# A change to a kernel

A Trainium2 kernel in raw Bass for eight cores. Each change is traced through the code before it is run; then its result is given, and at the end why.

## The inputs

From the reference program:

~~~python
D_MODEL = 1024
BATCH = 1
SEQ = 1024
DEPTH = 1
FOURIER_GROUPS = 8
FOURIER_GROUP_DIM = 128
FOURIER_WIDTH = FOURIER_GROUPS * FOURIER_GROUP_DIM
ATTN_HEAD_DIM = 64
N_HEADS = D_MODEL // (2 * ATTN_HEAD_DIM)
QK_WIDTH = N_HEADS * 2 * ATTN_HEAD_DIM
V_WIDTH = N_HEADS * 2 * ATTN_HEAD_DIM
IN_WIDTH = FOURIER_WIDTH + 2 * QK_WIDTH + V_WIDTH
N_BRANCHES = 2
D_FF = ((-(-8 * D_MODEL // 3) + 255) // 256) * 256
PLE_DIM = 256
Q_BLOCK = 128
RMS_EPS = 1e-6
kernel_name = "hybrid_fnet_diffattn_encoder_block"
_drawn_inputs = setup_inputs
def setup_inputs(seed: int = 0) -> dict:
    key = jax.random.key(seed)
    ks = jax.random.split(key, 24)
    f32 = jnp.float32
    def w(k, shape, fan_in):
        return jax.random.normal(k, shape, f32) * (fan_in ** -0.5)
    def gain(k, shape):
        return 1.0 + 0.02 * jax.random.normal(k, shape, f32)
    L = DEPTH
    return {
        "x": jax.random.normal(ks[0], (BATCH, SEQ, D_MODEL), f32),
        "p": jax.random.normal(ks[1], (DEPTH, BATCH, SEQ, PLE_DIM), f32),
        "g_mix": gain(ks[2], (L, D_MODEL)),
        "w_in": w(ks[3], (L, D_MODEL, IN_WIDTH), D_MODEL),
        "lambda_q1": 0.1 * jax.random.normal(ks[4], (L, ATTN_HEAD_DIM), f32),
        "lambda_k1": 0.1 * jax.random.normal(ks[5], (L, ATTN_HEAD_DIM), f32),
        "lambda_q2": 0.1 * jax.random.normal(ks[6], (L, ATTN_HEAD_DIM), f32),
        "lambda_k2": 0.1 * jax.random.normal(ks[7], (L, ATTN_HEAD_DIM), f32),
        "g_subln": gain(ks[8], (L, 2 * ATTN_HEAD_DIM)),
        "w_fourier_out": w(ks[9], (L, FOURIER_WIDTH, D_MODEL), FOURIER_WIDTH),
        "w_attn_out": w(ks[10], (L, V_WIDTH, D_MODEL), V_WIDTH),
        "w_branch_gate": w(ks[11], (L, D_MODEL, N_BRANCHES * D_MODEL), D_MODEL),
        "b_branch_gate": 0.02 * jax.random.normal(ks[12], (L, N_BRANCHES * D_MODEL), f32),
        "w_o": w(ks[13], (L, D_MODEL, D_MODEL), D_MODEL),
        "g_ffn": gain(ks[14], (L, D_MODEL)),
        "w_ffn_gate": w(ks[15], (L, D_MODEL, D_FF), D_MODEL),
        "w_ffn_up": w(ks[16], (L, D_MODEL, D_FF), D_MODEL),
        "w_ffn_down": w(ks[17], (L, D_FF, D_MODEL), D_FF),
        "g_ple": gain(ks[18], (L, D_MODEL)),
        "w_ple_gate": w(ks[19], (L, D_MODEL, D_MODEL), D_MODEL),
        "w_ple_proj": w(ks[20], (L, PLE_DIM, D_MODEL), PLE_DIM),
        "g_final": gain(ks[21], (D_MODEL,)),
    }
def setup_inputs(seed=0):
    import zlib
    import numpy as np
    out = dict(_drawn_inputs(seed))
    spreads = {}
    factors = {'g_mix': 3.477,
     'lambda_k1': 4.497,
     'lambda_q2': 4.742,
     'g_subln': 6.993,
     'b_branch_gate': 8.0,
     'g_ffn': 4.655,
     'g_ple': 8.0,
     'g_final': 2.75}
    for name, (base, spread) in spreads.items():
        noise = np.random.default_rng([zlib.crc32(name.encode()), seed]).standard_normal(out[name].shape)
        drawn = base * np.exp(spread * noise) if base else spread * noise
        out[name] = __import__('jax').numpy.asarray(drawn.astype(out[name].dtype))
    for name, factor in factors.items():
        out[name] = (out[name] * factor).astype(out[name].dtype)
    return out
~~~

## The kernel

This version passes the check below. Parts that the changes do not touch are left out, as marked.

~~~python
from contextlib import ExitStack
import concourse.bass as bass
from concourse import mybir
F32 = mybir.dt.float32
F32R = mybir.dt.float32r
ALU = mybir.AluOpType
ACT = mybir.ActivationFunctionType
CORES = 8
P = 128
SEQ = 1024
D = 1024
KT = D // P
TT = SEQ // P
HALF = 512
MIRROR = P // 2
GROUPS = 8
HEADS = 8
HD = 64
PAIRS = HEADS // 2
D_FF = 2816
PLE = 256
EPS = 1e-6
LAMBDA_INIT = 0.8 - 0.6
NJ = -(-D_FF // HALF)
FF_WIDTH = [min(HALF, D_FF - HALF * j) for j in range(NJ)]
CHUNK = 1024
RAW_SLOTS = 10
HI_SLOTS = 6
POOL_EVERY = 5
SCORE_SLOTS = 2
MORE_SLOTS = 6
def column_chunks(name, c0, width=HALF):
    per = CHUNK // width
    return [(name, per * q, per, c0, width) for q in range(KT // per)]
def row_chunks(name, first, count):
    return [(name, r, 1, 0, D) for r in range(first, first + count)]
def parts(kind):
    return 4 if kind in "VAO" else 2
def step_weights(s):
    kind, c = s[:2]
# ... lines 41 to 51 left out
    elif kind in ("FG", "FU"):
        chunks = column_chunks({"FG": "w_ffn_gate", "FU": "w_ffn_up"}[kind], HALF * c, FF_WIDTH[c])
    elif kind in COLUMNS:
# ... lines 55 to 60 left out
COLUMNS = {"Q": ("w_in", D), "U": ("w_in", 0), "G": ("w_branch_gate", 0), "F": ("w_fourier_out", 0),
           "A": ("w_attn_out", 0), "O": ("w_o", 0), "PG": ("w_ple_gate", 0)}
BESIDE_NORM = (("K", 0, 0), ("K", 1, 0))
ORDER = {
# ... lines 65 to 72 left out
ORDER = {engine: [(step[:-1], int(step[-1])) for step in steps.split()] for engine, steps in ORDER.items()}
XS_SLOTS = 3
X_IN_CHUNK = (6, 7, 8, 9)
def schedule():
    def unit(kind, c):
        return [(kind, c, n) for n in range(parts(kind))]
# ... lines 79 to 101 left out
SCHEDULE = schedule()
STREAM = []
FIRST, COUNT = {}, {}
for _s in list(BESIDE_NORM) + SCHEDULE:
    FIRST[_s], COUNT[_s] = len(STREAM), len(step_weights(_s))
    STREAM += step_weights(_s)
N_CHUNKS = len(STREAM)
MERGES = {("A", 0, 3): 0, ("A", 1, 3): 1}
MAKES_CHUNKS = {_s: _after[0][-1] != "T" and _after[0] not in ("CH", "OS", "ON")
                and _after not in MERGES and _second not in MERGES
                for _s, _after, _second in zip(SCHEDULE, SCHEDULE[1:] + [("end",)], SCHEDULE[2:] + [("end",)] * 2)}
WIDER = FIRST["V", PAIRS - 1, 0] + RAW_SLOTS
TURN = {}
for _s in list(BESIDE_NORM) + SCHEDULE:
    if _s[0] in "KV":
        TURN[_s] = len(TURN)
    elif _s[0] in "QUGFO" and _s[2] == 0:
        TURN[_s[:2]] = len(TURN)
GATES = {("G", 1, 0): 0, ("F", 0, 0): 1, ("A", 1, 1): 2, ("G", 3, 1): 3}
T_AT = {s: n for n, s in enumerate(s for s in SCHEDULE if s[0] == "T")}
K_AT = {s: n for n, s in enumerate(s for s in TURN if s[0] == "K")}
ST_AT = {s: n for n, s in enumerate(s for s in SCHEDULE if s[0] in ("oT", "mT", "x1T", "pT", "gT", "x2T"))}
ST_BANK = {"oT": (2, 3), "mT": (2, 3), "x1T": (0, 1), "pT": (4,), "gT": (6, 7) * 3, "x2T": (6, 7)}
def used_up():
    done, count = {}, 0
    for s in list(BESIDE_NORM) + SCHEDULE:
        if s[0] in "KV" or s[:2] == ("D", NJ - 1):
            count += COUNT[(*s[:2], 0)] if s[2] == (3 if s[0] == "V" else 1) else 0
        else:
            count += COUNT[s]
        done[s] = count
    return done
USED = used_up()
def slot(j):
    if j < WIDER:
        return (j - WIDER) % RAW_SLOTS
    return (j - WIDER + RAW_SLOTS) % (RAW_SLOTS + MORE_SLOTS)
def slot_loads(j):
    return sum(slot(i) == slot(j) for i in range(j + 1))
def on_pool(j):
    return j < len(BESIDE_NORM) or FIRST["Q", 0, 0] <= j < FIRST["PP", 0, 0] and j % POOL_EVERY == POOL_EVERY - 1
def lo_count(j, pool):
    return sum(on_pool(i) == pool for i in range(j + 1))
def tiles(ap):
    return ap.rearrange("p (f c) -> p f c", c=P)
def encoder_layer(nc, x, p, stream, g_mix, lambda_q1, lambda_k1, lambda_q2, lambda_k2, g_subln,
                  b_branch_gate, g_ffn, g_ple, g_final, ident_in, chan_in, pos_in, mask_in,
                  distance_in, q_scale_in, out):
    ctx = ExitStack()
    with ctx:
        arena_bytes = 212736
        ctx.enter_context(nc.sbuf_tensor("arena", [P, arena_bytes // 4], F32))
        base = 16512
        def place(name, at, shape, dt=F32):
            size = 4
            for n in shape[1:]:
                size *= n
            assert at % 32 == 0 and at + size <= arena_bytes, (name, at, size)
            return nc.alloc_sbuf_tensor_at(name, shape, dt, offset=base + at)
        def sem(name):
            return ctx.enter_context(nc.semaphore(name))
        K = 1024
        h_hi = place("h_hi", 0, [P, TT, KT, P], F32R)
        h_lo = place("h_lo", 32 * K, [P, TT, KT, P], F32R)
        HI, RAW = 64 * K, (64 + 4 * HI_SLOTS) * K
        w_hi_buf = [place(f"w_hi{r}", HI + 4 * K * r, [P, CHUNK], F32R) for r in range(HI_SLOTS)]
        raw_at = [RAW + 4 * K * r for r in range(RAW_SLOTS)] + [n * K for n in (184, 188, 8, 12, 16, 20)]
        w_raw = [place(f"w_raw{r}", at, [P, CHUNK]) for r, at in enumerate(raw_at)]
        w_lo_buf = [place(f"w_lo{r}", at, [P, CHUNK], F32R) for r, at in enumerate(raw_at)]
# ... lines 171 to 218 left out
        def column(name, n):
            used[0] += 32 * (-(-n // 8))
            return place(name, used[0] - 32 * (-(-n // 8)), [P, n])
# ... lines 222 to 227 left out
        r_mean, r_rstd = column("r_mean", 4), column("r_rstd", 4)
        r_sum, shifted = column("r_sum", 1), column("shifted", TT + HEADS + 3)
        neg_half, eps_col = column("neg_half", 1), column("eps_col", 1)
        x_own = place("x_own", 128 * K, [P, D])
        gain_ffn = place("gain_ffn", 132 * K, [P, D])
        gain_ple = place("gain_ple", 136 * K, [P, D])
        gain_final = place("gain_final", 140 * K, [P, D])
        p_raw = place("p_raw", 180 * K, [P, PLE])
        pt_hi = place("pt_hi", 181 * K, [P, PLE // P, P], F32R)
        pt_lo = place("pt_lo", 182 * K, [P, PLE // P, P], F32R)
        xg = place("xg", 4 * K, [P, D])
        silu = [place(f"silu{r}", (24 + 2 * r) * K, [P, HALF]) for r in range(2)]
        gu = [place(f"gu{r}", (28 + 2 * r) * K, [P, HALF]) for r in range(2)]
        gt_hi = [place(f"gt_hi{r}", (36 + 2 * r) * K, [P, 4, P], F32R) for r in range(2)]
        gt_lo = [place(f"gt_lo{r}", (40 + 2 * r) * K, [P, 4, P], F32R) for r in range(2)]
        ot_hi = place("ot_hi", 36 * K, [P, KT, P], F32R)
        ot_lo = place("ot_lo", 40 * K, [P, KT, P], F32R)
        mt_hi = place("mt_hi", 24 * K, [P, KT, P], F32R)
        mt_lo = place("mt_lo", 28 * K, [P, KT, P], F32R)
        x1t_hi = place("x1t_hi", 44 * K, [P, KT, P], F32R)
        x1t_lo = place("x1t_lo", 48 * K, [P, KT, P], F32R)
        gated_a = place("gated_a", 52 * K, [P, D])
        merged = place("merged", 56 * K, [P, D])
        x1 = place("x1", 60 * K, [P, D])
        x2 = place("x2", 148 * K, [P, D])
        x2t_hi = place("x2t_hi", 152 * K, [P, KT, P], F32R)
        x2t_lo = place("x2t_lo", 156 * K, [P, KT, P], F32R)
        ple = place("ple", 160 * K, [P, D])
        x3 = place("x3", 164 * K, [P, D])
        junk = place("junk", 168 * K, [P, D])
        x3g = place("x3g", 172 * K, [P, D])
        y = place("y", 176 * K, [P, D])
        banks = ctx.enter_context(nc.psum_tensor("banks", [P, 8, HALF], F32))
        def bank(i, lo=0, hi=HALF):
            return banks[:, i, lo:hi]
        def half(n):
            return slice(n * HALF, (n + 1) * HALF)
# ... lines 265 to 270 left out
        raw_in = [sem(f"raw_in{r}") for r in range(RAW_SLOTS + MORE_SLOTS)]
        w_hi, w_lo_dve, w_lo_pool, chunk_done = sem("w_hi"), sem("w_lo_dve"), sem("w_lo_pool"), sem("chunk_done")
# ... lines 273 to 279 left out
        q_tp, q_his, q_los = sem("q_tp"), sem("q_his"), sem("q_los")
        lam_dots, lam_exped, lam_ready, sub_ready = sem("lam_dots"), sem("lam_exped"), sem("lam_ready"), sem("sub_ready")
        score_done, biased, max_ready, exped = sem("score_done"), sem("biased"), sem("max_ready"), sem("exped")
        inv_done, coef_done, diff_done = sem("inv_done"), sem("coef_done"), sem("diff_done")
        t_done, t_his, t_los = sem("t_done"), sem("t_his"), sem("t_los")
        pv_done, o_parted, o_summed = sem("pv_done"), sem("o_parted"), sem("o_summed")
        o_sq, o_inv, o_done = sem("o_sq"), sem("o_inv"), sem("o_done")
        at_done, at_hid, at_lod = sem("at_done"), sem("at_hid"), sem("at_lod")
        chan_hid, chan_lod, ut_done, ut_copied = sem("chan_hid"), sem("chan_lod"), sem("ut_done"), sem("ut_copied")
        fold_step, b_done, b_hid = sem("fold_step"), sem("b_done"), sem("b_hid")
        b1_lod, b2_lod = sem("b1_lod"), sem("b2_lod")
        ch_done, ft_hid, ft_lod = sem("ch_done"), sem("ft_hid"), sem("ft_lod")
        st_done, st_his, st_los = sem("st_done"), sem("st_his"), sem("st_los")
        sig_done, gated, m_done, xg_done = sem("sig_done"), sem("gated"), sem("m_done"), sem("xg_done")
        x_added, r_sq, r_summed, r_inv = sem("x_added"), sem("r_sq"), sem("r_summed"), sem("r_inv")
        silu_done, gu_done, d_half = sem("silu_done"), sem("gu_done"), sem("d_half")
        ple_sig, ple_mul, x3_done, x3g_done = sem("ple_sig"), sem("ple_mul"), sem("x3_done"), sem("x3g_done")
        y_done = [sem(f"y_done{n}") for n in range(2)]
        out_stored = sem("out_stored")
        block = ctx.enter_context(nc.Block())
        def ge(eng, s, value):
            if value > 0:
                eng.wait_ge(s, value)
        def product_done(s):
            kind, c = s[:2]
            if kind == "K" and s[2] == 0:
                return k_half, c + 1
            if kind == "V" and s[2] < 3:
                return v_part, 3 * c + s[2] + 1
            if s == ("D", NJ - 1, 0):
                return d_half, 1
            return chunk_done, USED[s]
        gates = (gate_f, gate_a)
        def turn_of(s):
            return TURN.get(s, TURN.get(s[:2]))
        def turn_bank(turn):
            return bank(6 + turn % 2)
        def pair_tiles(ap):
            return ap.rearrange("p (t e) -> p t e", e=2 * P)
        def st_width(s):
            return {"pT": PLE // P, "gT": FF_WIDTH[s[1]] // P if s[0] == "gT" else 0}.get(s[0], 4)
        def st_dst(s):
            kind, n = s
            part = slice(4 * n, 4 * n + 4)
            if kind == "oT":
                return ot_hi[:, part, :], ot_lo[:, part, :]
            if kind == "mT":
                return mt_hi[:, part, :], mt_lo[:, part, :]
            if kind == "x1T":
                return x1t_hi[:, part, :], x1t_lo[:, part, :]
            if kind == "pT":
                return pt_hi[:], pt_lo[:]
            if kind == "gT":
                return gt_hi[n % 2][:, 0:st_width(s), :], gt_lo[n % 2][:, 0:st_width(s), :]
            return x2t_hi[:, part, :], x2t_lo[:, part, :]
        def st_bank(s):
            return bank(ST_BANK[s[0]][s[1]], 0, P * st_width(s))
        @block.sync
        def _(sp):
            def load_chunk(j):
                if WIDER <= j < WIDER + SCORE_SLOTS:
                    sp.wait_ge(score_done, 2 * HEADS)
                elif WIDER <= j < WIDER + MORE_SLOTS:
                    sp.wait_ge(chunk_done, USED["V", PAIRS - 1, 3])
                elif j in X_IN_CHUNK:
                    sp.wait_ge(xs_lod, TT - len(X_IN_CHUNK) + X_IN_CHUNK.index(j) + 1)
                else:
                    ge(sp, chunk_done, j - (RAW_SLOTS if j < WIDER else RAW_SLOTS + MORE_SLOTS) + 1)
                sp.dma_start(w_raw[slot(j)][:], stream[j]).then_inc(raw_in[slot(j)], 16)
            def load_x(t):
                sp.dma_start(x_tiles[t][:], x[t]).then_inc(x_in[t], 16)
            def load_bias(n, gate):
                sp.dma_start(gate[:], b_branch_gate[:, n * D:(n + 1) * D].to_broadcast([P, D])).then_inc(bias_in[n], 16)
# ... lines 353 to 366 left out
            for j in range(FIRST["K", 1, 0] + 1, N_CHUNKS):
# ... lines 368 to 379 left out
                if j == WIDER - 1:
                    sp.wait_ge(score_done, 2 * HEADS)
                    sp.dma_start(x_own[:], x[0]).then_inc(late_in, 16)
                    sp.dma_start(gain_ffn[:], g_ffn.to_broadcast([P, D])).then_inc(late_in, 16)
# ... lines 384 to 386 left out
                        .then_inc(late_in, 16)
            for n in range(2):
                sp.wait_ge(y_done[n], 1)
                sp.dma_start(out[:, half(n)], y[:, half(n)]).then_inc(out_stored, 16)
            sp.wait_ge(out_stored, 32)
        @block.gpsimd
        def _(pool):
            made, shifts = [0], [0]
            def inverse_rms(rstd, mean, eps, done):
                n = shifts[0] = shifts[0] + 1
                nc.gpsimd.tensor_tensor(shifted[:, n - 1:n], mean, eps, ALU.add).then_inc(shift_done, 1)
                pool.wait_ge(shift_done, n)
                nc.gpsimd.tensor_tensor(rstd, shifted[:, n - 1:n], neg_half[:], ALU.pow).then_inc(done, 1)
            def own_los_until(n):
                for i in range(made[0], min(n, N_CHUNKS)):
                    if on_pool(i):
                        pool.wait_ge(w_hi, i + 1)
                        nc.gpsimd.tensor_tensor(w_lo_buf[slot(i)][:], w_raw[slot(i)][:],
                                                w_hi_buf[i % HI_SLOTS][:].bitcast(F32), ALU.subtract)\
                            .then_inc(w_lo_pool, 1)
                made[0] = max(made[0], n)
            nc.gpsimd.memset(neg_half[:], -0.5).then_inc(pool_ready, 1)
            nc.gpsimd.memset(eps_col[:], EPS).then_inc(pool_ready, 1)
            pool.wait_ge(pool_ready, 2)
            for step, t in ORDER["gpsimd"]:
                if step == "rms":
                    pool.wait_ge(x_sq, t + 1)
                    inverse_rms(x_rstd[:, t:t + 1], x_mean[:, t:t + 1], eps_col[:], x_inv)
                elif step == "chunk":
                    own_los_until(t + 1)
                else:
                    pool.wait_ge(xs_hid, t + 1)
                    ge(pool, a_done, t - XS_SLOTS + 1)
                    r = t % XS_SLOTS
                    nc.gpsimd.tensor_tensor(xs_lo[r][:], x_tiles[t][:], xs_hi[r][:].bitcast(F32),
                                            ALU.subtract).then_inc(xs_lod, 1)
            pool.wait_ge(sub_in, 16)
            nc.gpsimd.tensor_scalar(sub_gain[:], sub_gain[:], 1.0 - LAMBDA_INIT, None, ALU.mult)\
                .then_inc(sub_ready, 1)
            own_los_until(HI_SLOTS)
            for s in SCHEDULE:
                kind, c = s[:2]
                if kind == "OS":
                    pool.wait_ge(o_sq, c + 1)
                    inverse_rms(o_rstd[:, c:c + 1], o_mean[:, c:c + 1], o_eps[:, c:c + 1], o_inv)
                elif s == ("UT", 1):
                    pool.wait_ge(chan_hid, 1)
                    nc.gpsimd.tensor_tensor(chan_lo[:], chan_raw[:], chan_hi[:].bitcast(F32), ALU.subtract)\
                        .then_inc(chan_lod, 1)
                    pool.wait_ge(b_hid, 1)
                    nc.gpsimd.tensor_tensor(b1_lo[:], b1[:], b1_hi[:].bitcast(F32), ALU.subtract).then_inc(b1_lod, 1)
                elif s in (("x1T", 1), ("x2T", 1)):
                    n = 0 if kind == "x1T" else 1
                    pool.wait_ge(r_sq, n + 1)
                    inverse_rms(r_rstd[:, n:n + 1], r_mean[:, n:n + 1], eps_col[:], r_inv)
                if MAKES_CHUNKS[s]:
                    own_los_until(USED[s] + HI_SLOTS)
            pool.wait_ge(r_sq, 3)
            nc.gpsimd.tensor_tensor(r_sum[:], r_mean[:, 2:3], eps_col[:], ALU.add).then_inc(r_summed, 1)
            pool.wait_ge(r_summed, 1)
            pool.wait_ge(r_sq, 4)
            inverse_rms(r_rstd[:, 2:3], r_mean[:, 3:4], r_sum[:], r_inv)
        @block.scalar
        def _(act):
            made = [0]
            def his_until(n):
                for i in range(made[0], min(n, N_CHUNKS)):
                    act.wait_ge(raw_in[slot(i)], 16 * slot_loads(i))
                    ge(act, chunk_done, i - HI_SLOTS + 1)
                    nc.scalar.copy(w_hi_buf[i % HI_SLOTS][:], w_raw[slot(i)][:]).then_inc(w_hi, 1)
                made[0] = max(made[0], n)
            def square(src, dst, mean, done, width=D):
                nc.scalar.activation(dst, src, ACT.Square, scale=width ** -0.5, accum_out=mean).then_inc(done, 1)
            def natural_hi(t):
                act.wait_ge(xn_done, t + 1)
                ge(act, a_done, t - XS_SLOTS + 1)
                nc.scalar.copy(xs_hi[t % XS_SLOTS][:], x_tiles[t][:]).then_inc(xs_hid, 1)
            def transposed_hi(t):
                for n in range(2):
                    act.wait_ge(n_tp, 2 * t + n + 1)
                    nc.scalar.copy(h_hi[:, t, 4 * n:4 * n + 4, :], tiles(bank(2 * (t % 2) + n))).then_inc(n_hi, 1)
            def keys_hi(s):
                c, n = s[1:]
                act.wait_ge(*product_done(s))
                src = turn_bank(TURN[s])
                for i in range(2):
                    ins = nc.scalar.copy(k2[c % 2][own[i], i, half(n)], src[own[i], :])
                ins.then_inc(k_his, 1)
            def square_x(t):
                act.wait_ge(x_in[t], 16)
                square(x_tiles[t][:], x_squares[t][:], x_mean[:, t:t + 1], x_sq)
            for step, t in ORDER["scalar"]:
# ... lines 479 to 488 left out
                else:
                    act.wait_ge(pos_ld, 16)
                    nc.scalar.copy(pos_hi[:], pos_raw[:]).then_inc(pos_hid, 1)
            his_until(HI_SLOTS)
            for s in SCHEDULE:
# ... lines 494 to 496 left out
                elif s == ("PS", TT - 1):
                    for n in range(2):
                        act.wait_ge(a_done, TT + n)
                        nc.scalar.copy(a_nat[:, half(n)], bank(4 + n)).then_inc(a_copied, 1)
                elif kind == "QT":
                    act.wait_ge(q_tp, c + 1)
# ... lines 503 to 508 left out
                elif kind == "V":
                    act.wait_ge(*product_done(s))
                    ge(act, pv_done, 2 * c)
                    nc.scalar.copy(v2[:, 2 * s[2]:2 * s[2] + 2, 0, :], pair_tiles(turn_bank(TURN[s]))).then_inc(v_his, 1)
                elif kind == "S":
                    if c == 0:
# ... lines 515 to 521 left out
                elif kind == "T":
                    act.wait_ge(t_done, T_AT[s] + 1)
                    ge(act, pv_done, c)
                    nc.scalar.copy(wt_hi[:, 4 * s[2]:4 * s[2] + 4, :], tiles(bank(4))).then_inc(t_his, 1)
                elif kind == "PV":
                    act.wait_ge(pv_done, c + 1)
                    ge(act, o_done, c)
                    nc.scalar.copy(o_part[:], bank(5, P, 2 * P)).then_inc(o_parted, 1)
                elif kind == "OS":
                    act.wait_ge(o_summed, c + 1)
                    square(o_sum[:], o_part[:], o_mean[:, c:c + 1], o_sq, P)
                elif kind == "AT":
                    act.wait_ge(at_done, c + 1)
                    nc.scalar.copy(at_hi[:, 4 * c:4 * c + 4, :], tiles(bank(c))).then_inc(at_hid, 1)
                elif kind == "UT":
                    act.wait_ge(ut_done, c + 1)
                    nc.scalar.copy(ut[:, 4 * c:4 * c + 4, :], tiles(bank(2 + c))).then_inc(ut_copied, 1)
                    if c == 1:
                        act.wait_ge(chan_ld, 32)
                        nc.scalar.copy(chan_hi[:], chan_raw[:]).then_inc(chan_hid, 1)
                elif kind == "CH":
                    for n in range(2):
                        act.wait_ge(ch_done, n + 1)
                        nc.scalar.copy(ft_hi[:, 4 * n:4 * n + 4, :], tiles(bank(n))).then_inc(ft_hid, 1)
                elif s == ("Q", 1, 1):
                    for n, (src, dst) in enumerate(((b1, b1_hi), (b2, b2_hi))):
                        act.wait_ge(b_done, n + 1)
                        nc.scalar.copy(dst[:], src[:]).then_inc(b_hid, 1)
                elif s in GATES:
                    act.wait_ge(turn_read, TURN["G", GATES[s]] + 1)
                    gate = gates[GATES[s] // 2][:, half(GATES[s] % 2)]
                    nc.scalar.activation(gate, gate, ACT.Sigmoid).then_inc(sig_done, 1)
                elif s in ST_AT:
                    act.wait_ge(st_done, ST_AT[s] + 1)
                    nc.scalar.copy(st_dst(s)[0], tiles(st_bank(s))).then_inc(st_his, 1)
                    if s == ("x1T", 1):
                        act.wait_ge(turn_read, TURN["O", 1] + 1)
                        square(x1[:], junk[:], r_mean[:, 0:1], r_sq)
                    if s == ("x2T", 1):
                        act.wait_ge(x_added, 2)
                        square(x2[:], junk[:], r_mean[:, 1:2], r_sq)
                elif kind == "FG" and s[2] == 1:
                    act.wait_ge(*product_done(s))
                    act.wait_ge(r_inv, 1)
                    ge(act, gu_done, c - 1)
                    w = FF_WIDTH[c]
                    nc.scalar.activation(silu[c % 2][:, 0:w], bank(c % 2, 0, w), ACT.Silu, scale=r_rstd[:, 0:1])\
                        .then_inc(silu_done, 1)
                elif kind == "PG" and s[2] == 1:
                    act.wait_ge(*product_done(s))
                    act.wait_ge(r_inv, 2)
                    nc.scalar.activation(ple[:, half(c)], bank(2 + c), ACT.Sigmoid, scale=r_rstd[:, 1:2])\
                        .then_inc(ple_sig, 1)
                if MAKES_CHUNKS[s]:
                    his_until(USED[s] + HI_SLOTS)
            for n in range(2):
                act.wait_ge(x3_done, n + 1)
                square(x3[:, half(n)], junk[:, half(n)], r_mean[:, 2 + n:3 + n], r_sq)
            act.wait_ge(r_inv, 3)
            act.wait_ge(x3g_done, 1)
            nc.scalar.activation(y[:, half(0)], x3g[:, half(0)], ACT.Copy, scale=r_rstd[:, 2:3]).then_inc(y_done[0], 1)
        @block.vector
        def _(dve):
            made = [0]
            def lo_part(dst, src, hi):
                return nc.vector.tensor_tensor(dst, src, hi.bitcast(F32), ALU.subtract)
            def los_until(n):
                for i in range(made[0], min(n, N_CHUNKS)):
                    if not on_pool(i):
                        dve.wait_ge(w_hi, i + 1)
                        lo_part(w_lo_buf[slot(i)][:], w_raw[slot(i)][:], w_hi_buf[i % HI_SLOTS][:])\
                            .then_inc(w_lo_dve, 1)
                made[0] = max(made[0], n)
            def normed(t):
                dve.wait_ge(gain_in, 16)
                dve.wait_ge(x_inv, t + 1)
                nc.vector.scalar_tensor_tensor(x_tiles[t][:], x_tiles[t][:], x_rstd[:, t:t + 1], gain_mix[:],
                                               ALU.mult, ALU.mult).then_inc(xn_done, 1)
            def keys_lo(s):
                c, n = s[1:]
                dve.wait_ge(k_his, K_AT[s] + 1)
                src = turn_bank(TURN[s])
                for i in range(2):
                    ins = nc.vector.tensor_tensor(k2[c % 2][own[1 - i], i, half(n)], src[own[i], :],
                                                  k2[c % 2][own[i], i, half(n)].bitcast(F32), ALU.subtract)
                ins.then_inc(turn_read, 1)
            def queries(c):
                dve.wait_ge(q_scale_ld, 16)
                dve.wait_ge(chunk_done, USED["Q", c, 1])
                nc.vector.tensor_tensor(tiles(q_nat[:, half(c)]), tiles(turn_bank(TURN["Q", c])),
                                        q_scale[:, 4 * c:4 * c + 4].unsqueeze(2).broadcast_to([P, 4, P]), ALU.mult)\
                    .then_inc(turn_read, 1)
            for step, t in ORDER["vector"]:
                if step == "norm":
                    normed(t)
                elif step == "turn":
                    for n in range(2):
                        dve.wait_ge(n_hi, 2 * t + n + 1)
                        part = (slice(None), t, slice(4 * n, 4 * n + 4), slice(None))
                        lo_part(h_lo[part], tiles(bank(2 * (t % 2) + n)), h_hi[part]).then_inc(n_lo, 1)
                elif step == "keys":
                    keys_lo(BESIDE_NORM[t])
                else:
                    dve.wait_ge(pos_hid, 1)
                    lo_part(pos_lo[:], pos_raw[:], pos_hi[:]).then_inc(pos_lod, 1)
            dve.wait_ge(lam_in, 64)
            for r in range(2):
# ... lines 629 to 631 left out
            def diff(h):
                sum0, sum1 = exp_sum[:, 2 * h:2 * h + 1], exp_sum[:, 2 * h + 1:2 * h + 2]
                col = slice(h, h + 1)
                dve.wait_ge(exped, 2 * h + 2)
                nc.vector.reciprocal(inv_sum[:, col], sum1).then_inc(inv_done, 1)
                nc.vector.scalar_tensor_tensor(o_eps[:, col], sum0, EPS, sum0, ALU.mult, ALU.mult)
                dve.wait_ge(inv_done, h + 1)
                nc.vector.scalar_tensor_tensor(coef[:, col], sum0, neg_lam[:], inv_sum[:, col], ALU.mult, ALU.mult)\
                    .then_inc(coef_done, 1)
                dve.wait_ge(coef_done, h + 1)
                nc.vector.scalar_tensor_tensor(probs[0][:], probs[1][:], coef[:, col], probs[0][:],
                                               ALU.mult, ALU.add).then_inc(diff_done, 1)
            def fold():
                cos, sin = ut[:, :, 0:MIRROR], ut[:, :, MIRROR:P]
                m = mask[:].unsqueeze(1).broadcast_to([P, GROUPS, MIRROR])
                nc.vector.tensor_tensor(b2[:, :, MIRROR:P], sin, m, ALU.mult).then_inc(fold_step, 1)
                nc.vector.tensor_tensor(mixed[:], cos, m, ALU.mult).then_inc(fold_step, 1)
                nc.vector.tensor_copy(b1[:, :, 0:MIRROR], cos)
                dve.wait_ge(fold_step, 2)
                nc.vector.tensor_tensor(kept[:], sin, b2[:, :, MIRROR:P], ALU.subtract).then_inc(fold_step, 1)
                dve.wait_ge(fold_step, 3)
                nc.vector.tensor_tensor(b1[:, :, MIRROR:P], mixed[:], kept[:], ALU.add).then_inc(b_done, 1)
                nc.vector.tensor_scalar(b2[:, :, 0:MIRROR], b2[:, :, MIRROR:P], -1.0, None, ALU.mult)\
                    .then_inc(b_done, 1)
            for s in SCHEDULE:
# ... lines 657 to 659 left out
                elif kind == "Q" and s[2] == 1:
                    queries(c)
                    if c == 1:
                        dve.wait_ge(b_hid, 2)
                        lo_part(b2_lo[:], b2[:], b2_hi[:]).then_inc(b2_lod, 1)
                elif kind == "QT":
                    dve.wait_ge(q_his, c + 1)
# ... lines 667 to 671 left out
                elif kind == "V":
                    dve.wait_ge(v_his, 4 * c + s[2] + 1)
                    toks = slice(2 * s[2], 2 * s[2] + 2)
                    lo_part(v2[:, toks, 1, :], pair_tiles(turn_bank(TURN[s])), v2[:, toks, 0, :]).then_inc(turn_read, 1)
                elif kind == "S":
                    if c == 0:
                        dve.wait_ge(distance_ld, 16)
                        dve.wait_ge(lam_exped, 1)
                        nc.vector.scalar_tensor_tensor(neg_lam[:], lam_exp[:, 1:2], -LAMBDA_INIT, lam_exp[:, 0:1],
                                                       ALU.add, ALU.subtract).then_inc(lam_ready, 1)
                        dve.wait_ge(lam_ready, 1)
                    for i in range(2):
# ... lines 684 to 686 left out
                        nc.vector.tensor_tensor_reduce(
                            probs[i][:], banks[:, 2 * i:2 * i + 2, :].rearrange("p b n -> p (b n)"),
                            distance[:], 1.0, -3.0e38, ALU.add, ALU.max, row_max[:, col]).then_inc(biased, 1)
                        dve.wait_ge(biased, 2 * c + i + 1)
                        nc.vector.tensor_scalar(neg_max[:, col], row_max[:, col], -(2.0 ** -(c + 1)), None, ALU.mult)\
                            .then_inc(max_ready, 1)
                    diff(c)
                elif kind == "T":
                    dve.wait_ge(t_his, T_AT[s] + 1)
                    part = (slice(None), slice(4 * s[2], 4 * s[2] + 4), slice(None))
                    lo_part(wt_lo[part], tiles(bank(4)), wt_hi[part]).then_inc(t_los, 1)
                elif kind == "AT":
                    dve.wait_ge(at_hid, c + 1)
                    part = (slice(None), slice(4 * c, 4 * c + 4), slice(None))
                    lo_part(at_lo[part], tiles(bank(c)), at_hi[part]).then_inc(at_lod, 1)
                elif kind == "OS":
                    dve.wait_ge(o_parted, c + 1)
# ... lines 704 to 721 left out
                elif kind == "CH":
                    for n in range(2):
                        dve.wait_ge(ft_hid, n + 1)
                        part = (slice(None), slice(4 * n, 4 * n + 4), slice(None))
                        lo_part(ft_lo[part], tiles(bank(n)), ft_hi[part]).then_inc(ft_lod, 1)
                elif kind == "F" and s[2] == 1:
                    dve.wait_ge(*product_done(s))
# ... lines 729 to 748 left out
                elif s in ST_AT:
                    dve.wait_ge(st_his, ST_AT[s] + 1)
                    hi, lo = st_dst(s)
                    lo_part(lo, tiles(st_bank(s)), hi).then_inc(st_los, 1)
                elif kind == "FU" and s[2] == 1:
                    w = FF_WIDTH[c]
# ... lines 755 to 761 left out
                elif kind == "D" and c == NJ - 1:
# ... lines 763 to 766 left out
                    nc.vector.tensor_tensor(xg[:, half(n)], x2[:, half(n)], gain_ple[:, half(n)], ALU.mult)\
                        .then_inc(xg_done, 1)
                elif kind == "PG" and s[2] == 1:
                    dve.wait_ge(ple_sig, c + 1)
                    nc.vector.tensor_tensor(ple[:, half(c)], bank(c), ple[:, half(c)], ALU.mult).then_inc(ple_mul, 1)
# ... lines 772 to 774 left out
                    dve.wait_ge(x3_done, c + 1)
                    nc.vector.tensor_tensor(x3g[:, half(c)], x3[:, half(c)], gain_final[:, half(c)], ALU.mult)\
                        .then_inc(x3g_done, 1)
                if MAKES_CHUNKS[s]:
                    los_until(USED[s] + HI_SLOTS)
            dve.wait_ge(r_inv, 3)
            dve.wait_ge(x3g_done, 2)
            nc.vector.tensor_scalar(y[:, half(1)], x3g[:, half(1)], r_rstd[:, 2:3], None, ALU.mult).then_inc(y_done[1], 1)
        @block.tensor
        def _(pe):
            def passes(out_ap, a_hi, a_lo, b_hi, b_lo, first, last):
                for q, (a, b) in enumerate(((a_hi, b_hi), (a_hi, b_lo), (a_lo, b_hi))):
                    ins = nc.tensor.matmul(out_ap, a, b, start=first and q == 0, stop=last and q == 2)
                return ins
            def chunk(j, width):
                pe.wait_ge(w_hi, j + 1)
                if on_pool(j):
                    pe.wait_ge(w_lo_pool, lo_count(j, True))
                else:
                    pe.wait_ge(w_lo_dve, lo_count(j, False))
                return [b[:].rearrange("p (k n) -> p k n", n=width)
                        for b in (w_hi_buf[j % HI_SLOTS], w_lo_buf[slot(j)])]
            def columns(s, out_ap, a_hi, a_lo, width=HALF):
                per = CHUNK // width
                for q in range(COUNT[s]):
                    hi, lo = chunk(FIRST[s] + q, width)
                    for i in range(per):
                        k = per * (COUNT[s] * s[2] + q) + i
                        ins = passes(out_ap, a_hi[:, k, :], a_lo[:, k, :], hi[:, i, :], lo[:, i, :],
                                     k == 0, k == KT - 1)
                    ins.then_inc(chunk_done, 1)
            def transposes(out_bank, src, n, done):
                for f in range(n):
                    ins = nc.tensor.transpose(bank(out_bank, f * P, (f + 1) * P), src[:, f * P:(f + 1) * P], ident[:])
                ins.then_inc(done, 1)
            own_hi, own_lo = h_hi[:, 0, :, :], h_lo[:, 0, :, :]
            def turn_starts(s):
                if s[0] in "KV" or s[2] == 0:
                    ge(pe, turn_read, turn_of(s) - 1)
            def keys(s):
                c, n = s[1:]
                turn_starts(s)
                pe.wait_ge(n_lo, TT * (n + 1))
                hi, lo = chunk(FIRST["K", c, 0], P)
                toks = slice(4 * n, 4 * n + 4)
                for k in range(KT):
                    ins = passes(tiles(turn_bank(TURN[s])), hi[:, k, :], lo[:, k, :], h_hi[:, toks, k, :],
                                 h_lo[:, toks, k, :], k == 0, k == KT - 1)
                ins.then_inc(chunk_done if n else k_half, 1)
            def position_sums(t):
                pe.wait_ge(xs_lod, t + 1)
                pe.wait_ge(pos_lod, 1)
                for n in range(2):
                    ins = passes(bank(4 + n), pos_hi[:, t, :], pos_lo[:, t, :], xs_hi[t % XS_SLOTS][:, half(n)],
                                 xs_lo[t % XS_SLOTS][:, half(n)], t == 0, t == TT - 1)
                    if t == TT - 1 or n == 1:
                        ins.then_inc(a_done, 1)
# ... lines 832 to 842 left out
            for s in SCHEDULE:
# ... lines 844 to 850 left out
                elif kind == "V":
                    parts = [chunk(FIRST[kind, c, 0] + q, 2 * P) for q in range(2)]
                    for i in range(2):
                        t = 2 * s[2] + i
                        for k in range(KT):
# ... lines 856 to 858 left out
                            if t == TT - 1 and k % 4 == 3:
                                ins.then_inc(chunk_done, 1)
                    if s[2] < 3:
                        ins.then_inc(v_part, 1)
# ... lines 863 to 926 left out
                elif kind == "A":
                    pe.wait_ge(biased, 2 * HEADS)
                    pe.wait_ge(st_los, ST_AT["oT", s[2] // 2] + 1)
                    columns(s, bank(c), ot_hi, ot_lo)
# ... lines 931 to 933 left out
                elif s in ST_AT:
                    if kind == "oT":
                        pe.wait_ge(o_done, 4 * (c + 1))
                        pe.wait_ge(biased, 2 * HEADS)
                        src = o_nat[:, half(c)]
                    elif kind == "mT":
# ... lines 940 to 953 left out
                        if c >= 2:
                            pe.wait_ge(st_los, ST_AT["gT", c - 2] + 1)
                        src = gu[c % 2][:]
                    else:
                        pe.wait_ge(xg_done, 3 + c)
                        pe.wait_ge(st_los, ST_AT["gT", NJ - 2 + c] + 1)
                        src = xg[:, half(c)]
                    transposes(ST_BANK[kind][c], src, st_width(s), st_done)
                elif kind in ("FG", "FU"):
                    w = FF_WIDTH[c]
                    if s[2] == 0:
                        if c >= 2:
                            pe.wait_ge(*((silu_done, c - 1) if kind == "FG" else (gu_done, c - 1)))
                        else:
                            pe.wait_ge(st_los, ST_AT["x1T" if kind == "FG" else "mT", c] + 1)
                    pe.wait_ge(st_los, ST_AT["x1T", s[2]] + 1)
                    columns(s, bank((0 if kind == "FG" else 2) + c % 2, 0, w), x1t_hi, x1t_lo, w)
                elif kind == "D":
                    if c == s[2] == 0:
                        pe.wait_ge(o_summed, HEADS)
                        pe.wait_ge(st_los, ST_AT["pT", 0] + 1)
                    last = c == NJ - 1
                    n_rows = COUNT[kind, c, 0] if last else 2
                    for i in range(n_rows):
                        row = (4 * c - 2 if last else 4 * c + 2 * s[2]) + i
                        pe.wait_ge(st_los, ST_AT["gT", row // 4] + 1)
                        hi, lo = chunk((FIRST[kind, c, 0] if last else FIRST[s]) + i, D)
                        for n in (s[2],) if last else range(2):
                            ins = passes(bank(4 + n),
                                         gt_hi[row // 4 % 2][:, row % 4, :], gt_lo[row // 4 % 2][:, row % 4, :],
                                         hi[:, 0, half(n)], lo[:, 0, half(n)], row == 0, row == D_FF // P - 1)
                        if not last or s[2] == 1:
                            ins.then_inc(chunk_done, 1)
                    if last and s[2] == 0:
                        ins.then_inc(d_half, 1)
                elif kind == "PP":
                    pe.wait_ge(st_los, ST_AT["pT", 0] + 1)
                    pe.wait_ge(silu_done, NJ)
                    k = s[2]
                    hi, lo = chunk(FIRST[s], D)
                    for n in range(2):
                        ins = passes(bank(n), pt_hi[:, k, :], pt_lo[:, k, :], hi[:, 0, half(n)], lo[:, 0, half(n)],
                                     k == 0, k == PLE // P - 1)
                    ins.then_inc(chunk_done, 1)
                elif kind == "PG":
                    pe.wait_ge(gu_done, NJ)
                    pe.wait_ge(st_los, ST_AT["x2T", s[2]] + 1)
                    columns(s, bank(2 + c), x2t_hi, x2t_lo)
VECTORS = ["g_mix", "lambda_q1", "lambda_k1", "lambda_q2", "lambda_k2", "g_subln", "b_branch_gate",
           "g_ffn", "g_ple", "g_final"]
def core_tokens(c):
    near = [MIRROR * c + i for i in range(MIRROR)]
    return near + [SEQ - k if k else SEQ // 2 for k in near]
def token_order(c):
    mine = core_tokens(c)
    return mine + [t for t in range(SEQ) if t not in set(mine)]
# ... lines 1010 to 1026 left out
def kernel(**inputs):
# ... lines 1028 to 1032 left out
    for j, (name, k, n, c0, width) in enumerate(STREAM):
# ... lines 1034 to 1043 left out
    args = [nc.dram_tensor(n, a.shape, _mybir.dt.from_np(a.dtype), kind="ExternalInput").ap()
            for n, a in maps[0].items()]
    args.append(nc.dram_tensor("out_0_dram", (P, D), _mybir.dt.float32, kind="ExternalOutput").ap())
# ... lines 1047 to 1053 left out
~~~

## The check

Each version is built for the chip and then run in the instruction-level simulator with its race detector on. The run must end, and the outputs must be finite and agree with the reference within bounds. A version can fail by a data race, a semaphore race, a deadlock, NaN or inf, wrong values, a read of memory that it has not written, or a refusal by the build. The simulator fills memory that was never written with NaN and refuses most reads of bytes that still belong to an earlier tile. The race detector takes semaphore waits and drains, with what follows from them, as order. Queue order serves between TensorE's matmuls and transposes, except in the row-tile case below; on another engine it does not order a compute instruction's write after an earlier compute instruction's read, whatever the distance. It also counts as data races, when nothing orders them, two engines on one PSUM bank and 32-partition quadrant, reads included; two matmuls from different row tiles of one tiling mode into one bank and quadrant; and two Pool instructions in which different Q7 cores both read or both write the same 16 partitions, the cores being counted from each operand's start partition. A wait on an engine's compute instruction covers its earlier compute instructions. Most reads of SBUF or PSUM bytes last written under another tensor's name are refused, padding included.

## Change 1, to the kernel above

~~~diff
--- before.py
+++ after.py
@@ -140,8 +140,18 @@
     return sum(slot(i) == slot(j) for i in range(j + 1))
 def on_pool(j):
     return j < len(BESIDE_NORM) or FIRST["Q", 0, 0] <= j < FIRST["PP", 0, 0] and j % POOL_EVERY == POOL_EVERY - 1
+def whole(j):
+    return FIRST["FG", 0, 0] <= j < FIRST["PP", 0, 0] and WHOLE_STEP[j] in ("FG", "FU") and j % WHOLE_EVERY == 0
+WHOLE_EVERY = 4
+WHOLE_STEP = {FIRST[_s] + _n: _s[0] for _s in SCHEDULE for _n in range(COUNT[_s])}
+def hi_count(j):
+    return sum(not whole(i) for i in range(j + 1))
+def hi_slot(j):
+    return (hi_count(j) - 1) % HI_SLOTS
+def hi_owner(j):
+    return [i for i in range(j) if not whole(i)][-HI_SLOTS]
 def lo_count(j, pool):
-    return sum(on_pool(i) == pool for i in range(j + 1))
+    return sum(on_pool(i) == pool and not whole(i) for i in range(j + 1))
 def tiles(ap):
     return ap.rearrange("p (f c) -> p f c", c=P)
 def encoder_layer(nc, x, p, stream, g_mix, lambda_q1, lambda_k1, lambda_q2, lambda_k2, g_subln,
@@ -246,6 +256,7 @@
         mt_lo = place("mt_lo", 28 * K, [P, KT, P], F32R)
         x1t_hi = place("x1t_hi", 44 * K, [P, KT, P], F32R)
         x1t_lo = place("x1t_lo", 48 * K, [P, KT, P], F32R)
+        x1t = place("x1t", 176 * K, [P, KT, P])
         gated_a = place("gated_a", 52 * K, [P, D])
         merged = place("merged", 56 * K, [P, D])
         x1 = place("x1", 60 * K, [P, D])
@@ -292,6 +303,7 @@
         st_done, st_his, st_los = sem("st_done"), sem("st_his"), sem("st_los")
         sig_done, gated, m_done, xg_done = sem("sig_done"), sem("gated"), sem("m_done"), sem("xg_done")
         x_added, r_sq, r_summed, r_inv = sem("x_added"), sem("r_sq"), sem("r_summed"), sem("r_inv")
+        x1t_done = sem("x1t_done")
         silu_done, gu_done, d_half = sem("silu_done"), sem("gu_done"), sem("d_half")
         ple_sig, ple_mul, x3_done, x3g_done = sem("ple_sig"), sem("ple_mul"), sem("x3_done"), sem("x3g_done")
         y_done = [sem(f"y_done{n}") for n in range(2)]
@@ -399,10 +411,10 @@
                 nc.gpsimd.tensor_tensor(rstd, shifted[:, n - 1:n], neg_half[:], ALU.pow).then_inc(done, 1)
             def own_los_until(n):
                 for i in range(made[0], min(n, N_CHUNKS)):
-                    if on_pool(i):
-                        pool.wait_ge(w_hi, i + 1)
+                    if on_pool(i) and not whole(i):
+                        pool.wait_ge(w_hi, hi_count(i))
                         nc.gpsimd.tensor_tensor(w_lo_buf[slot(i)][:], w_raw[slot(i)][:],
-                                                w_hi_buf[i % HI_SLOTS][:].bitcast(F32), ALU.subtract)\
+                                                w_hi_buf[hi_slot(i)][:].bitcast(F32), ALU.subtract)\
                             .then_inc(w_lo_pool, 1)
                 made[0] = max(made[0], n)
             nc.gpsimd.memset(neg_half[:], -0.5).then_inc(pool_ready, 1)
@@ -451,9 +463,12 @@
             made = [0]
             def his_until(n):
                 for i in range(made[0], min(n, N_CHUNKS)):
+                    if whole(i):
+                        continue
                     act.wait_ge(raw_in[slot(i)], 16 * slot_loads(i))
-                    ge(act, chunk_done, i - HI_SLOTS + 1)
-                    nc.scalar.copy(w_hi_buf[i % HI_SLOTS][:], w_raw[slot(i)][:]).then_inc(w_hi, 1)
+                    if hi_count(i) > HI_SLOTS:
+                        act.wait_ge(chunk_done, hi_owner(i) + 1)
+                    nc.scalar.copy(w_hi_buf[hi_slot(i)][:], w_raw[slot(i)][:]).then_inc(w_hi, 1)
                 made[0] = max(made[0], n)
             def square(src, dst, mean, done, width=D):
                 nc.scalar.activation(dst, src, ACT.Square, scale=width ** -0.5, accum_out=mean).then_inc(done, 1)
@@ -554,6 +569,9 @@
                 elif s in ST_AT:
                     act.wait_ge(st_done, ST_AT[s] + 1)
                     nc.scalar.copy(st_dst(s)[0], tiles(st_bank(s))).then_inc(st_his, 1)
+                    if kind == "x1T":
+                        act.wait_ge(biased, 2 * HEADS)
+                        nc.scalar.copy(x1t[:, 4 * c:4 * c + 4, :], tiles(st_bank(s))).then_inc(x1t_done, 1)
                     if s == ("x1T", 1):
                         act.wait_ge(turn_read, TURN["O", 1] + 1)
                         square(x1[:], junk[:], r_mean[:, 0:1], r_sq)
@@ -587,9 +605,9 @@
                 return nc.vector.tensor_tensor(dst, src, hi.bitcast(F32), ALU.subtract)
             def los_until(n):
                 for i in range(made[0], min(n, N_CHUNKS)):
-                    if not on_pool(i):
-                        dve.wait_ge(w_hi, i + 1)
-                        lo_part(w_lo_buf[slot(i)][:], w_raw[slot(i)][:], w_hi_buf[i % HI_SLOTS][:])\
+                    if not on_pool(i) and not whole(i):
+                        dve.wait_ge(w_hi, hi_count(i))
+                        lo_part(w_lo_buf[slot(i)][:], w_raw[slot(i)][:], w_hi_buf[hi_slot(i)][:])\
                             .then_inc(w_lo_dve, 1)
                 made[0] = max(made[0], n)
             def normed(t):
@@ -787,17 +805,27 @@
                     ins = nc.tensor.matmul(out_ap, a, b, start=first and q == 0, stop=last and q == 2)
                 return ins
             def chunk(j, width):
-                pe.wait_ge(w_hi, j + 1)
+                pe.wait_ge(w_hi, hi_count(j))
                 if on_pool(j):
                     pe.wait_ge(w_lo_pool, lo_count(j, True))
                 else:
                     pe.wait_ge(w_lo_dve, lo_count(j, False))
                 return [b[:].rearrange("p (k n) -> p k n", n=width)
-                        for b in (w_hi_buf[j % HI_SLOTS], w_lo_buf[slot(j)])]
+                        for b in (w_hi_buf[hi_slot(j)], w_lo_buf[slot(j)])]
             def columns(s, out_ap, a_hi, a_lo, width=HALF):
                 per = CHUNK // width
                 for q in range(COUNT[s]):
-                    hi, lo = chunk(FIRST[s] + q, width)
+                    j = FIRST[s] + q
+                    if whole(j):
+                        pe.wait_ge(raw_in[slot(j)], 16 * slot_loads(j))
+                        raw = w_raw[slot(j)][:].rearrange("p (k n) -> p k n", n=width)
+                        for i in range(per):
+                            k = per * (COUNT[s] * s[2] + q) + i
+                            pe.wait_ge(x1t_done, k // 4 + 1)
+                            ins = nc.tensor.matmul(out_ap, x1t[:, k, :], raw[:, i, :], start=k == 0, stop=k == KT - 1)
+                        ins.then_inc(chunk_done, 1)
+                        continue
+                    hi, lo = chunk(j, width)
                     for i in range(per):
                         k = per * (COUNT[s] * s[2] + q) + i
                         ins = passes(out_ap, a_hi[:, k, :], a_lo[:, k, :], hi[:, i, :], lo[:, i, :],
@@ -966,6 +994,8 @@
                             pe.wait_ge(*((silu_done, c - 1) if kind == "FG" else (gu_done, c - 1)))
                         else:
                             pe.wait_ge(st_los, ST_AT["x1T" if kind == "FG" else "mT", c] + 1)
+                            if kind == "FG":
+                                pe.wait_ge(x1t_done, c + 1)
                     pe.wait_ge(st_los, ST_AT["x1T", s[2]] + 1)
                     columns(s, bank((0 if kind == "FG" else 2) + c % 2, 0, w), x1t_hi, x1t_lo, w)
                 elif kind == "D":
~~~

### Trace

1. Inventory of the diff, in order.
 - Helpers: `whole(j)` picks chunks with `j % 4 == 0` of FG/FU steps between `FIRST["FG",0,0]` and `FIRST["PP",0,0]`. `hi_count`, `hi_slot` and `hi_owner` renumber the hi slots, and `lo_count` skips whole chunks.
 - `x1t`: new F32 tensor [P, 8, 128] at 176 K, 4 KiB, on the bytes of `y`.
 - New semaphore `x1t_done`.
 - Pool `own_los_until`: skips whole chunks, waits `w_hi` at `hi_count(i)`.
 - Scalar `his_until`: skips whole chunks, waits `chunk_done` at `hi_owner(i) + 1`.
 - Scalar `x1T` branch: a second copy of `st_bank(s)`, into `x1t`.
 - Vector `los_until`: same renumbering.
 - Tensor `chunk` and `columns`: renumbering; whole chunks take one F32 matmul per k, straight from `w_raw`.
 - Tensor FG start: extra wait on `x1t_done`, `c + 1`.

2. Helper domain. `WHOLE_STEP[j]` is looked up only from the first FG chunk up to PP. `STREAM` is filled by walking `SCHEDULE`, and the dictionary covers every `FIRST[_s] + _n` of it, so a key in that range exists. `WHOLE_STEP` and `WHOLE_EVERY` are defined after the function but before any call. A D chunk has `_s[0] == "D"`, so `chunk()` in D, PP and V is never called on a whole chunk. `step_weights` and `schedule` are partly left out; the argument needs only their contiguity.

3. Hi slots. Before the first FG chunk F nothing is whole, so `hi_count(i) = i + 1` and `hi_slot(i) = i % 6`. For i = 6, `hi_owner` is 0 and the wait is `chunk_done >= 1`, equal to the old `i - 6 + 1`. For i = 5, `hi_count` is 6 and there is no wait, as before. Taking w as the first whole chunk: chunk w+1 has count w+1, thus slot w % 6, whose last user is w-6. The list of non-whole chunks below w+1 ends w-6, ..., w-1, and its sixth from the end is w-6. The owner matches the slot. The owner is never later than i-6, so the wait is no stronger than the old one and creates no cycle.

4. `w_hi` values. PE, Pool and DVE wait `hi_count(j)`, and ACT increments once per non-whole chunk in order. `lo_count` drops whole chunks on both the pool and vector sides, matching the skipped increments. These counts agree.

5. Raw slot of a whole chunk. Does anything overwrite `w_raw[slot(j)]` under the PE read? The in-place lo writers skip it. The next DMA into the slot waits `chunk_done` at j - 16 + 1 for its own j, which the matmul `ins.then_inc(chunk_done, 1)` supplies after the reads. The DMA wrote the bytes under the name `w_raw`. PE waits `raw_in[slot(j)]` at `16 * slot_loads(j)`, and the following load on that semaphore is behind the `chunk_done` just named, so no other increment can meet the wait. Closed.

6. Matmul shapes. At width 512, per = 2, each chunk holds `[P, 2, 512]` and COUNT is 2 per part, giving k = 4·s[2] + 2q + i. At width 256 (the last FF block, 2816 - 2560), per = 4 with one chunk per part. Output is at most 512 fp32, one bank. `start=k == 0` and `stop=k == KT - 1` keep one group per bank, so a mixed group still has exactly one first and one last matmul. Both operands are F32 in SBUF. PE waits `x1t_done` at k // 4 + 1: for k 0..3 value 1, for k 4..7 value 2, matching the halves ACT writes.

7. Bytes of `x1t`, 176 K to 180 K. `p_raw` starts at 180 K and `x3g` ends at 176 K. `y` is written only after `r_inv` 3, which follows the x3 halves and thus later PE products. What was there earlier is in left-out placements; the ACT wait `biased, 2 * HEADS` suggests a tensor of the score phase, and this is not guessed further.

8. The second ACT copy. ACT now runs, for `("x1T", c)`:
 `act.wait_ge(st_done, ST_AT[s] + 1)`
 `nc.scalar.copy(st_dst(s)[0], tiles(st_bank(s))).then_inc(st_his, 1)`
 `act.wait_ge(biased, 2 * HEADS)`
 `nc.scalar.copy(x1t[:, 4 * c:4 * c + 4, :], tiles(st_bank(s))).then_inc(x1t_done, 1)`
 `ST_BANK["x1T"]` is (0, 1) and the width is 4 tiles, so for c = 0 both copies read all of bank 0 on 128 partitions.
 Who else touches bank 0 then? Vector, in its `s in ST_AT` branch:
 `dve.wait_ge(st_his, ST_AT[s] + 1)`
 `lo_part(lo, tiles(st_bank(s)), hi).then_inc(st_los, 1)`
 `st_his` comes from the first ACT copy. Once it lands, DVE may read bank 0 while ACT issues the second read of bank 0.

9. Could a wait separate them? The `biased` wait is for 16 increments; these all belong to the score phase, and PE already waits `biased, 2 * HEADS` before oT, well before x1T. It is met already and says nothing about this `lo_part`. ACT has no `st_los` wait between the two copies, and the DVE branch has no `x1t_done` wait. Earlier `st_los` progress concerns earlier transposes only. So neither access is ordered before the other, in either direction.

10. Do two reads matter? The Trainium skill's PSUM page says any two different engines on one bank and 32-partition quadrant collide, ScalarE reading against VectorE reading included, and that readers then mostly get wrong data. The check counts such reads as a race too. The same holds for c = 1 on bank 1.

11. Remaining places. PE writes bank 0 next in FG 0, behind `st_los` of x1T 0 and the new `x1t_done, c + 1`; FG 1 does the same for bank 1. Those overwrites are ordered after both readers. ACT's first copy against DVE is ordered by `st_his`. ACT's extra work is behind already satisfied semaphores, so no cycle appears.

12. Weighing. The renumbering and raw-chunk reads hold. The unordered ACT and DVE reads of banks 0 and 1 at x1T exist on every schedule, since no semaphore joins them. The hidden placement at 176 K is only a lesser doubt. The forecast is that the race detector would report a PSUM bank conflict between the `x1t` copy and the `x1T` `lo_part`.

Verdict before the run: it fails with a data race (chance of passing: 4 in 100).

### Result

The version failed with a data race.

~~~text
PsumBankConflict: PSUM bank conflict (core 0): DVE READ(banks) and the earlier Activation READ(banks) both use PSUM bank 0, partitions 0-31, and nothing orders them: the earlier instruction is Activation instruction #234 and engine DVE is only synchronized with Activation instructions through #233.
Prior Instruction I-1256 : ACT TensorCopy wait:S[biased]>=16 out=[dt.float32@x1t_196_set:[[1024, 128], [1, 512]]] in=[dt.float32@banks_set:[[4096, 128], [1, 512]]]  update:S[x1t_done]++1
Current Instruction I-2053 : DVE TensorTensor wait:S[st_his]>=5 out=[dt.float32r@x1t_lo_195_set:[[1024, 128], [1, 512]]] in=[dt.float32@banks_set:[[4096, 128], [1, 512]], dt.float32@x1t_hi_194_set:[[1024, 128], [1, 512]]] op=AluOpType.subtract  update:S[st_los]++1
~~~

## Trying a fix

Steps 8 to 10 found it: Activation #234 is the `x1t` copy updating `x1t_done`. The DVE subtract waits only `st_his>=5`, given by #233, the `x1t_hi` copy. DVE must also wait on the later copy, at `c + 1`, for banks 0 and 1.

~~~diff
--- before.py
+++ after.py
@@ -767,4 +767,6 @@
                 elif s in ST_AT:
                     dve.wait_ge(st_his, ST_AT[s] + 1)
+                    if kind == "x1T":
+                        dve.wait_ge(x1t_done, c + 1)
                     hi, lo = st_dst(s)
                     lo_part(lo, tiles(st_bank(s)), hi).then_inc(st_los, 1)
~~~

The vector read of each bank now follows both scalar reads. The scalar copy needs only `st_done` and the long-met `biased` count of 16, neither of which depends on this subtract, so no cycle forms. Each half increments `x1t_done` once, which makes `c + 1` exact. The main risk is the earlier tenant of 176 K, whose placement is left out; it is likely guarded by `biased`. The renumbered slots and the raw F32 products recount correctly. Chance of passing: 86 in 100.

The patched version passed the check.

The pass confirms that the added wait orders both readers on bank 0 and, through `c + 1`, on bank 1; the patched version was not run on a chip. It cures the fault and keeps the whole change. It gives up only the overlap of the `x1T` subtract with the second ScalarE copy, which the rule forbids anyway. That `biased` guards 176 K was a guess at left-out lines; the pass fits it but does not show which wait does so.

## Why change 1 failed

The deciding rule is in the check: two engines on one PSUM bank and quadrant need an order, reads included. Before the change, ScalarE's single read carried `st_his` itself, so VectorE's wait covered it.

A chip could be harmed too, if the two reads overlap in time: the Trainium skill's PSUM page measured such reads raising `PSUM_COLLISION`, with mostly wrong data for the readers. No chip run of this kernel is shown.

The trace in hindsight. The verdict before the run was right, and steps 8 to 10 decided it. Step 7 left open what held 176 K to 180 K before `x1t`, because those placements are left out; the patched version keeps `x1t` and its `biased` wait there and passes, which settles that doubt for the simulator only. The same pass supports the renumbering of steps 3 and 4 and the raw-chunk reads of steps 5 and 6, which it leaves unchanged. Step 2 relied on the contiguity of partly hidden helpers.

To carry over. When a change adds a second read of a PSUM bank on one engine after the instruction whose semaphore releases another engine's read of that bank, check that the new read is ordered against the other engine's read, either before it, as the patch does, or after it, because reads of one bank and quadrant by ScalarE and VectorE collide as well.
